# A change to a kernel

A Trainium2 kernel in Tile. Each change is traced through the code before it is run; then its result is given, and at the end why.

## The inputs

From the reference program:

~~~python
D_MODEL = 1024
BATCH = 1
SEQ = 512
DEPTH = 2
CHUNK = 64
N_A_LAYERS = DEPTH // 2
N_B_LAYERS = DEPTH - N_A_LAYERS
MLA_HEADS = 8
Q_LORA = 384
KV_LORA = 256
NOPE_DIM = 128
ROPE_DIM = 64
V_DIM = 128
ROPE_THETA = 10000.0
Q_BLOCK = 128
B_HEADS = 16
B_HEAD_DIM = 64
LEFT_CHUNKS = 8
BAND = (LEFT_CHUNKS + 1) * CHUNK
MAX_REL = 256
REL_TABLE = MAX_REL + CHUNK
D_FF = -(-8 * D_MODEL // (3 * 256)) * 256
EPS = 1e-6
DEPTH_2 = 1
N_HEADS = 8
HEAD_DIM = 64
N_KV_GROUPS = 2
HEADS_PER_GROUP = N_HEADS // N_KV_GROUPS
ATTN_WIDTH = N_HEADS * HEAD_DIM
KV_WIDTH = N_KV_GROUPS * HEAD_DIM
CMP_BLOCK = 32
CMP_STRIDE = 16
CMP_HIDDEN = 128
SEL_BLOCK = 64
SEL_TOP = 16
WINDOW = 512
Q_CHUNK = 64
FORCE_BONUS = 1.0e4
NEG_INF = -1.0e30
CONV_CH = 512
CONV_WIDTH = 31
FFN_DIM = 2816
FFN_CONV_WIDTH = 3
NORM_EPS = 1e-6
IN_SIZES = (ATTN_WIDTH, KV_WIDTH, KV_WIDTH, KV_WIDTH, KV_WIDTH, KV_WIDTH, KV_WIDTH,
            3 * N_HEADS, 2 * CONV_CH, 2 * D_MODEL)
N_IN = sum(IN_SIZES)
def setup_inputs(seed=0):
    out = dict(first_inputs(seed))
    for name, value in second_inputs(seed + 1).items():
        if name != "x":
            out[name + "_2"] = value
    return out
def setup_inputs(seed=0):
    import zlib
    import numpy as np
    out = dict(_drawn_inputs(seed))
    spreads = {}
    factors = {'norm1_g_2': 4.783,
     'cmp_pe_k_2': 8.0,
     'cmp_pe_v_2': 7.585,
     'cmp_k_w1_2': 5.377,
     'cmp_k_w2_2': 5.47,
     'conv_dw_b_2': 8.0,
     'conv_ln_g_2': 5.845,
     'conv_ln_b_2': 22.098,
     'norm2_g_2': 2.827,
     'ffn_dw_b_2': 7.447}
    for name, (base, spread) in spreads.items():
        noise = np.random.default_rng([zlib.crc32(name.encode()), seed]).standard_normal(out[name].shape)
        drawn = base * np.exp(spread * noise) if base else spread * noise
        out[name] = __import__('jax').numpy.asarray(drawn.astype(out[name].dtype))
    for name, factor in factors.items():
        out[name] = (out[name] * factor).astype(out[name].dtype)
    return out
~~~

## The kernel

This version passes the check below.

~~~python
import math
from contextlib import ExitStack
import concourse.bass as bass
import concourse.tile as tile
from concourse import mybir
from concourse.masks import make_identity
F32 = mybir.dt.float32
F32R = mybir.dt.float32r
I32 = mybir.dt.int32
AF = mybir.ActivationFunctionType
ALU = mybir.AluOpType
AX = mybir.AxisListType
PSUM = bass.MemoryType.PSUM
P = 128
S = 512
D = 1024
NT = S // P
NK = D // P
FF = 2816
NF = FF // P
EPS = 1e-6
NEG = -1.0e30
MLA_H, Q_LORA, KV_LORA, NOPE, ROPE, VD = 8, 384, 256, 128, 64, 128
B_H, HD = 16, 64
N_H, G, J = 8, 2, 4
NCMP = 32
CONV_CH, CONV_W = 512, 31
PAD = CONV_W - 1
class Net:
    def __init__(self, ctx, tc, A, out):
        self.tc, self.nc, self.A, self.out = tc, tc.nc, A, out
        pool = lambda name, **k: ctx.enter_context(tc.tile_pool(name=name, **k))
        self.const = pool("const", bufs=1)
        self.wp = pool("wp", bufs=1)
        self.xp = pool("xp", bufs=1)
        self.scrp = pool("scrp", bufs=1)
        self.smallp = pool("smallp", bufs=8)
        self.psp = pool("psp", bufs=1, space=PSUM)
        self.n = 0
        nc = self.nc
        self.ident = self.const.tile([P, P], F32, name="ident")
        make_identity(nc, self.ident)
        self.nhalf = self.const.tile([P, 1], F32, name="nhalf")
        nc.gpsimd.memset(self.nhalf, -0.5)
        self.X = [self.xp.tile([P, D], F32, name=f"X{t}") for t in range(NT)]
        self.xH = self.xL = None
    def nm(self, s):
        self.n += 1
        return f"{s}_{self.n}"
    def ps(self, tag):
        bufs = {"a": 3, "s": 2, "t": 2, "o": 1}[tag]
        return self.psp.tile([P, 512], F32, tag=tag, bufs=bufs, name=self.nm("ps" + tag))
    def scr(self, cols=512, dtype=F32):
        return self.scrp.tile([P, 512], dtype, tag="scr", bufs=6, name=self.nm("scr"))[:, :cols]
    def small(self, cols=1):
        return self.smallp.tile([P, 4], F32, tag="sm", bufs=24, name=self.nm("sm"))[:, :cols]
    def gain(self, src, cols=D):
        t = self.scrp.tile([P, D], F32, tag="gain", bufs=2, name=self.nm("gain"))
        self.nc.sync.dma_start(t[:, :cols], src.to_broadcast([P, cols]))
        return t
    def split(self, H, L, src, scale=None):
        if scale is not None:
            self.nc.scalar.activation(H, src, AF.Copy, scale=scale)
            self.nc.vector.scalar_tensor_tensor(L, src, scale, H.bitcast(F32), op0=ALU.mult, op1=ALU.subtract)
            return
        self.nc.scalar.copy(H, src)
        self.nc.vector.tensor_sub(L, src, H.bitcast(F32))
    def wload(self, src, shape, gains=None):
        nc = self.nc
        a, b = shape
        n = a * b
        raw = self.wp.tile([P, 1024], F32, tag="raw", bufs=2, name=self.nm("raw"))
        H = self.wp.tile([P, 1024], F32R, tag="wH", bufs=5, name=self.nm("wH"))
        L = self.wp.tile([P, 1024], F32R, tag="wL", bufs=5, name=self.nm("wL"))
        view = lambda t: t[:, :n].rearrange("p (a b) -> p a b", a=a)
        raw3, H3, L3 = view(raw), view(H), view(L)
        nc.sync.dma_start(raw3, src)
        if gains is None:
            self.split(H[:, :n], L[:, :n], raw[:, :n])
        else:
            for i in range(a):
                g = gains[:, i:i + 1]
                nc.scalar.activation(H3[:, i], raw3[:, i], AF.Copy, scale=g)
                nc.vector.scalar_tensor_tensor(
                    L3[:, i], raw3[:, i], g, H3[:, i].bitcast(F32), op0=ALU.mult, op1=ALU.subtract)
        return H3, L3
    def mm3(self, ps, sH, sL, mH, mL, first, last):
        nc = self.nc
        nc.tensor.matmul(ps, sH, mH, start=first, stop=False)
        nc.tensor.matmul(ps, sH, mL, start=False, stop=False)
        nc.tensor.matmul(ps, sL, mH, start=False, stop=last)
    def projT(self, items, nk, xH, xL, segs=((0, S),)):
        for lo, hi in segs:
            for ps, wH, wL in items:
                for k in range(nk):
                    self.mm3(ps[:, lo:hi], wH(k), wL(k), xH(k)[:, lo:hi], xL(k)[:, lo:hi], k == 0, k == nk - 1)
    def rstd(self, ms, more=0.0):
        r = self.small()
        self.nc.gpsimd.tensor_scalar(r, ms, more, EPS, op0=ALU.add, op1=ALU.add)
        self.nc.gpsimd.tensor_tensor(r, r, self.nhalf, op=ALU.pow)
        return r
    def new_xT(self):
        self.xH = self.xp.tile([P, NK, S], F32R, tag="xH", name=self.nm("xH"))
        self.xL = self.xp.tile([P, NK, S], F32R, tag="xL", name=self.nm("xL"))
    def xh(self, k):
        return self.xH[:, k]
    def xl(self, k):
        return self.xL[:, k]
    def prenorm(self, t, g):
        nc = self.nc
        tok = slice(t * P, (t + 1) * P)
        ms = self.small(2)
        for h in range(2):
            nc.scalar.activation(self.scr(), self.X[t][:, h * 512:(h + 1) * 512], AF.Square,
                                 scale=1.0 / 32, accum_out=ms[:, h:h + 1])
        r = self.rstd(ms[:, 0:1], ms[:, 1:2])
        for h in range(2):
            xn = self.scr()
            xs = self.X[t][:, h * 512:(h + 1) * 512]
            if g is None:
                nc.vector.tensor_scalar(xn, xs, r, None, op0=ALU.mult)
            else:
                nc.vector.scalar_tensor_tensor(xn, xs, r, g[:, h * 512:(h + 1) * 512], op0=ALU.mult, op1=ALU.mult)
            ps = self.ps("s")
            for k in range(4):
                nc.tensor.transpose(ps[:, k * P:(k + 1) * P], xn[:, k * P:(k + 1) * P], self.ident)
            ps4 = ps.rearrange("p (k c) -> p k c", k=4)
            self.split(self.xH[:, 4 * h:4 * h + 4, tok], self.xL[:, 4 * h:4 * h + 4, tok], ps4)
    def down(self, nk, sH, sL, src, on_half, on_done):
        nch = nk // 2
        tail = 3
        acc = [[self.ps(x) for x in ("s", "s", "t", "o")], None]
        def block(h, c, H, L, t):
            tok = slice(t * P, (t + 1) * P)
            for i in range(2):
                k = 2 * c + i
                ps = acc[h][t]
                self.nc.tensor.matmul(ps, sH(k)[:, tok], H[:, i], start=k == 0, stop=False)
                self.nc.tensor.matmul(ps, sH(k)[:, tok], L[:, i], start=False, stop=False)
                self.nc.tensor.matmul(ps, sL(k)[:, tok], H[:, i], start=False, stop=k == nk - 1)
        for c in range(nch):
            w = self.wload(src(0, c), (2, 512))
            for t in range(NT):
                block(0, c, *w, t)
        for t in range(NT):
            on_half(t, acc[0][t])
        acc[1] = [self.ps(x) for x in ("a", "a", "a", "t")]
        for c in range(nch - tail):
            w = self.wload(src(1, c), (2, 512))
            for t in range(NT):
                block(1, c, *w, t)
        ws = [self.wload(src(1, c), (2, 512)) for c in range(nch - tail, nch)]
        for t in range(NT):
            for i, w in enumerate(ws):
                block(1, nch - tail + i, *w, t)
            on_done(t, acc[0][t], acc[1][t])
    def down_norm(self, nk, sH, sL, src, post_g, then):
        nc = self.nc
        ms = [self.small(2) for t in range(NT)]
        post_g = self.gain(post_g)
        then = then()
        def sq(t, ps, i):
            nc.scalar.activation(self.scr(), ps, AF.Square, scale=1.0 / 32, accum_out=ms[t][:, i:i + 1])
        def done(t, p0, p1):
            sq(t, p1, 1)
            r = self.rstd(ms[t][:, 0:1], ms[t][:, 1:2])
            for h, ps in enumerate((p0, p1)):
                c = slice(h * 512, (h + 1) * 512)
                y = self.scr()
                nc.vector.scalar_tensor_tensor(y, ps, r, post_g[:, c], op0=ALU.mult, op1=ALU.mult)
                nc.gpsimd.tensor_tensor(self.X[t][:, c], self.X[t][:, c], y, op=ALU.add)
            then(t)
        self.down(nk, sH, sL, src, lambda t, ps: sq(t, ps, 0), done)
    def down_add(self, nk, sH, sL, src, then):
        nc = self.nc
        then = then()
        def half(t, ps, h=0):
            c = slice(h * 512, (h + 1) * 512)
            nc.vector.tensor_add(self.X[t][:, c], self.X[t][:, c], ps)
        def done(t, p0, p1):
            half(t, p1, 1)
            then(t)
        self.down(nk, sH, sL, src, half, done)
    def ffn(self, wa, wb, wd, fin, conv=None):
        nc = self.nc
        with self.tc.tile_pool(name=self.nm("ffn"), bufs=1) as fp:
            fH = fp.tile([P, NF, S], F32R, name=self.nm("fH"))
            fL = fp.tile([P, NF, S], F32R, name=self.nm("fL"))
            def finish(f, pa, pb):
                if conv is None:
                    s = self.scr()
                    nc.scalar.activation(s, pa, AF.Silu)
                    o = self.scr()
                    nc.vector.tensor_mul(o, s, pb)
                else:
                    us = []
                    for ps, c in ((pa, f), (pb, NF + f)):
                        u = self.scr()
                        nc.scalar.activation(u, ps, AF.Identity, scale=conv[:, c, 2:3], bias=conv[:, c, 3:4])
                        for d in (1, 2):
                            nc.vector.scalar_tensor_tensor(
                                u[:, d:], ps[:, :S - d], conv[:, c, 2 - d:3 - d], u[:, d:], op0=ALU.mult, op1=ALU.add)
                        us.append(u)
                    nc.scalar.activation(us[0], us[0], AF.Silu)
                    o = us[0]
                    nc.vector.tensor_mul(o, us[0], us[1])
                self.split(fH[:, f], fL[:, f], o)
            f = 0
            while f < NF:
                n = 2 if f == 0 else 1
                items, segs = [], ((0, 256), (256, 512)) if f == 0 else ((0, S),)
                for g in range(f, f + n):
                    for w in (wa, wb):
                        H, L = self.wload(w(g), (NK, P))
                        items.append((self.ps("t" if len(items) == 3 else "a"),
                                      lambda k, H=H: H[:, k], lambda k, L=L: L[:, k]))
                self.projT(items, NK, self.xh, self.xl, segs)
                for g in range(n):
                    finish(f + g, items[2 * g][0], items[2 * g + 1][0])
                f += n
            fin(NF, lambda k: fH[:, k], lambda k: fL[:, k], wd)
    def softmax_pv(self, ap, scores, bias, gate, pv, first, last):
        nc = self.nc
        mn, sm, rc = self.small(NT), self.small(NT), self.small(NT)
        s = []
        for i in range(NT):
            n = (i + 1) * P
            c = slice(i, i + 1)
            ps = self.ps("s")[:, :n]
            scores(i, ps)
            si = ap.tile([P, n], F32, tag=f"s{i}", bufs=2, name=self.nm("s"))
            nc.vector.tensor_tensor_reduce(si, ps, bias[:, S - n:], op0=ALU.add, op1=ALU.min, scale=1.0,
                                           scalar=-NEG, accum_out=mn[:, c])
            nc.scalar.activation(si, si, AF.Exp, scale=-1.0, bias=mn[:, c], accum_out=sm[:, c])
            nc.vector.reciprocal(rc[:, c], sm[:, c])
            if gate is None:
                nc.vector.tensor_scalar(si, si, rc[:, c], None, op0=ALU.mult)
            elif i == NT - 1:
                nc.vector.tensor_mul(rc[:, c], rc[:, c], gate(i))
                nc.scalar.activation(si, si, AF.Copy, scale=rc[:, c])
            else:
                nc.vector.tensor_scalar(si, si, rc[:, c], gate(i), op0=ALU.mult, op1=ALU.mult)
            s.append(si)
        for j in range(NT):
            n = S - j * P
            pt = self.ps("t")[:, :n]
            for i in range(j, NT):
                nc.tensor.transpose(pt[:, (i - j) * P:(i - j + 1) * P], s[i][:, j * P:(j + 1) * P], self.ident)
            pH = ap.tile([P, n], F32R, tag=f"pH{j}", name=self.nm("pH"))
            pL = ap.tile([P, n], F32R, tag=f"pL{j}", name=self.nm("pL"))
            self.split(pH, pL, pt)
            pv(j, pH, pL, j * P, first and j == 0, last and j == NT - 1)
    def stack_q(self, ap, ps, half, scale=1.0, bufs=4):
        nc = self.nc
        q = ap.tile([P, S], F32R, tag="qs", bufs=bufs, name=self.nm("qs"))
        r = slice(64 * half, 64 * half + 64)
        o = slice(64 - 64 * half, 128 - 64 * half)
        nc.scalar.activation(q[r], ps[r], AF.Copy, scale=scale)
        nc.vector.scalar_tensor_tensor(q[o], ps[r], scale, q[r].bitcast(F32), op0=ALU.mult, op1=ALU.subtract)
        return q
    def stack_k(self, ap, ps, half, bufs, dma=True):
        nc = self.nc
        kA = ap.tile([P, S], F32R, tag="kA", bufs=bufs, name=self.nm("kA"))
        kB = ap.tile([P, S], F32R, tag="kB", bufs=bufs, name=self.nm("kB"))
        r = slice(64 * half, 64 * half + 64)
        o = slice(64 - 64 * half, 128 - 64 * half)
        nc.scalar.copy(kA[r], ps[r])
        nc.vector.tensor_sub(kB[r], ps[r], kA[r].bitcast(F32))
        if dma:
            nc.gpsimd.dma_start(kA[o], kA[r])
            nc.gpsimd.dma_start(kB[o], kB[r])
        else:
            nc.scalar.copy(kA[o], ps[r])
            nc.vector.tensor_sub(kB[o], ps[r], kA[r].bitcast(F32))
        return kA, kB
    def scores64(self, q, kA, kB):
        nc = self.nc
        def f(i, ps):
            n = (i + 1) * P
            qi = q[:, i * P:(i + 1) * P]
            nc.tensor.matmul(ps, qi, kA[:, :n], start=True, stop=False)
            nc.tensor.matmul(ps, qi, kB[:, :n], start=False, stop=True)
        return f
    def pv64(self, po, v):
        nc = self.nc
        def f(j, pH, pL, lo, first, last):
            nc.tensor.matmul(po[:, lo:], v(j), pH, start=first, stop=False)
            nc.tensor.matmul(po[:, lo:], v(j), pL, start=False, stop=last)
        return f
    def merge64(self, po, o, half):
        nc = self.nc
        r = slice(64 * half, 64 * half + 64)
        x = slice(64 - 64 * half, 128 - 64 * half)
        nc.scalar.copy(o[r], po[x])
        return nc.vector.tensor_add(o[r], o[r], po[r])
    def rope_tables(self, ap):
        nc, A = self.nc, self.A
        n = NT * 32
        pos_i = ap.tile([P, NT], I32, name="pos_i")
        nc.sync.dma_start(pos_i, A["positions"])
        pos = ap.tile([P, NT], F32, name="pos")
        nc.vector.tensor_copy(pos, pos_i)
        inv = ap.tile([P, 32], F32, name="inv")
        nc.sync.dma_start(inv, A["inv_freq"].to_broadcast([P, 32]))
        ang = self.scr(n)
        for t in range(NT):
            nc.vector.tensor_scalar(ang[:, t * 32:(t + 1) * 32], inv, pos[:, t:t + 1], None, op0=ALU.mult)
        MAGIC = 12582912.0
        INV2PI = 1.0 / (2.0 * math.pi)
        C = (6.28125, 0.0019340515136718750, 2.0 * math.pi - 6.28125 - 0.0019340515136718750)
        res = []
        for name, quarter in (("cos", 0.25), ("sin", 0.0)):
            k = self.scr(n)
            r = ap.tile([P, n], F32, name="r" + name)
            nc.vector.tensor_scalar(k, ang, INV2PI, quarter, op0=ALU.mult, op1=ALU.add)
            nc.vector.tensor_scalar(k, k, MAGIC, None, op0=ALU.add)
            nc.vector.tensor_scalar(k, k, MAGIC, None, op0=ALU.subtract)
            nc.vector.scalar_tensor_tensor(r, k, -C[0], ang, op0=ALU.mult, op1=ALU.add)
            for c in C[1:]:
                nc.vector.scalar_tensor_tensor(r, k, -c, r, op0=ALU.mult, op1=ALU.add)
            if quarter:
                nc.vector.tensor_scalar(r, r, math.pi / 2, None, op0=ALU.add)
            nc.vector.tensor_scalar(r, r, -3.1415925, 3.1415925, op0=ALU.max, op1=ALU.min)
            nc.scalar.activation(r, r, AF.Sin)
            res.append(r.rearrange("p (t f) -> p t f", t=NT))
        return res
    def rope(self, dst, src, cos, sin, h):
        nc = self.nc
        bc = lambda a: a.unsqueeze(1).to_broadcast([P, h, 32])
        t1, t2 = src[:, :, 0:32], src[:, :, 32:64]
        m = self.scr(2 * h * 32).rearrange("p (s h f) -> p s h f", s=2, h=h)
        nc.vector.tensor_mul(dst[:, :, 0:32], t1, bc(cos))
        nc.vector.tensor_mul(dst[:, :, 32:64], t2, bc(cos))
        nc.vector.tensor_mul(m[:, 0], t2, bc(sin))
        nc.vector.tensor_mul(m[:, 1], t1, bc(sin))
        nc.vector.tensor_sub(dst[:, :, 0:32], dst[:, :, 0:32], m[:, 0])
        nc.vector.tensor_add(dst[:, :, 32:64], dst[:, :, 32:64], m[:, 1])
    def mla(self, post_g, then):
        nc, A = self.nc, self.A
        scale = -(NOPE + ROPE) ** -0.5
        with self.tc.tile_pool(name="mla", bufs=1) as ap:
            cos, sin = self.rope_tables(ap)
            gqkv = self.gain(A["mla_g"], Q_LORA + KV_LORA)
            mask = self.scrp.tile([P, D], F32, tag="gain", bufs=2, name="cmask")[:, :S]
            nc.gpsimd.memset(mask, 0.0)
            nc.gpsimd.memset(mask[0:64, S - 64:], -NEG)
            NC = 6
            cH = ap.tile([P, NC, S], F32R, name="cH")
            cL = ap.tile([P, NC, S], F32R, name="cL")
            w1 = [self.wload(A["mla_wa1"][c], (2, 512)) for c in range(4)]
            pa = []
            for t in range(NT):
                tok = slice(t * P, (t + 1) * P)
                p = self.ps("aaao"[t])
                for k in range(NK):
                    H, L = w1[k // 2]
                    self.mm3(p, self.xh(k)[:, tok], self.xl(k)[:, tok], H[:, k % 2], L[:, k % 2], k == 0, k == NK - 1)
                pa.append(p)
            w2 = [self.wload(A["mla_wa2"][c], (4, 192)) for c in range(2)]
            for t in range(NT):
                tok = slice(t * P, (t + 1) * P)
                p1, p2 = pa[t], self.ps("s")
                for k in range(NK):
                    H, L = w2[k // 4]
                    self.mm3(p2[:, :192], self.xh(k)[:, tok], self.xl(k)[:, tok], H[:, k % 4], L[:, k % 4],
                             k == 0, k == NK - 1)
                ms = self.small(4)
                j = self.scr()
                nc.scalar.activation(j[:, :384], p1[:, :384], AF.Square, scale=Q_LORA ** -0.5, accum_out=ms[:, 0:1])
                nc.scalar.activation(j[:, 384:512], p1[:, 384:], AF.Square, scale=1 / 16, accum_out=ms[:, 1:2])
                nc.scalar.activation(j[:, 0:128], p2[:, :128], AF.Square, scale=1 / 16, accum_out=ms[:, 2:3])
                rq, rk = self.rstd(ms[:, 0:1]), self.rstd(ms[:, 1:2], ms[:, 2:3])
                n1, n2 = self.scr(), self.scr(256)
                nc.vector.scalar_tensor_tensor(n1[:, :384], p1[:, :384], rq, gqkv[:, :384], op0=ALU.mult, op1=ALU.mult)
                nc.vector.scalar_tensor_tensor(n1[:, 384:], p1[:, 384:], rk, gqkv[:, 384:512], op0=ALU.mult, op1=ALU.mult)
                nc.vector.scalar_tensor_tensor(n2[:, :128], p2[:, :128], rk, gqkv[:, 512:640], op0=ALU.mult, op1=ALU.mult)
                kr = n2[:, 128:].rearrange("p (h f) -> p h f", h=2)
                self.rope(kr[:, 0:1], p2[:, 128:192].unsqueeze(1), cos[:, t], sin[:, t], 1)
                nc.vector.tensor_copy(kr[:, 1:2], kr[:, 0:1])
                for n, src, lo in ((4, n1, 0), (2, n2, 4)):
                    ps = self.ps("t")
                    for b in range(n):
                        nc.tensor.transpose(ps[:, b * P:(b + 1) * P], src[:, b * P:(b + 1) * P], self.ident)
                    self.split(cH[:, lo:lo + n, tok], cL[:, lo:lo + n, tok],
                               ps[:, :n * P].rearrange("p (b c) -> p b c", b=n))
            kA, kB = cH[:, 5], cL[:, 5]
            qr = ap.tile([P, MLA_H, S], F32R, name="qr")
            wr = [self.wload(A["mla_wqr"][:, 0:2], (2, 512)), self.wload(A["mla_wqr"][:, 2:3], (1, 512))]
            for t in range(NT):
                tok = slice(t * P, (t + 1) * P)
                p = self.ps("a")
                for k in range(3):
                    H, L = wr[k // 2]
                    self.mm3(p, cH[:, k, tok], cL[:, k, tok], H[:, k % 2], L[:, k % 2], k == 0, k == 2)
                rot = self.scr()
                self.rope(rot.rearrange("p (h f) -> p h f", h=8), p.rearrange("p (h f) -> p h f", h=8),
                          cos[:, t], sin[:, t], 8)
                ps = self.ps("t")
                for b in range(4):
                    nc.tensor.transpose(ps[:, b * P:(b + 1) * P], rot[:, b * P:(b + 1) * P], self.ident)
                ps4 = ps.rearrange("p (b c) -> p b c", b=4)
                for half in range(2):
                    r = slice(64 * half, 64 * half + 64)
                    o = slice(64 - 64 * half, 128 - 64 * half)
                    nc.scalar.activation(qr[r, half::2, tok], ps4[r], AF.Copy, scale=scale)
                    nc.vector.scalar_tensor_tensor(qr[o, half::2, tok], ps4[r], scale,
                                                   qr[r, half::2, tok].bitcast(F32), op0=ALU.mult, op1=ALU.subtract)
            self.new_xT()
            oH, oL = self.xH, self.xL
            for hp in range(MLA_H // 2):
                wq = self.wload(A["mla_wqn"][hp], (3, 256))
                wkv = self.wload(A["mla_wkv"][hp], (2, 512))
                qn, kn = [], []
                for e in range(2):
                    for w, nk, base, off, lst, tag in ((wq, 3, 0, e * 128, qn, "qn"), (wkv, 2, 3, e * 256, kn, "kn")):
                        p = self.ps("a")
                        self.projT([(p, lambda k: w[0][:, k, off:off + P], lambda k: w[1][:, k, off:off + P])], nk,
                                   lambda k: cH[:, base + k], lambda k: cL[:, base + k])
                        H = ap.tile([P, S], F32R, tag=tag + "H", bufs=2, name=self.nm(tag))
                        L = ap.tile([P, S], F32R, tag=tag + "L", bufs=2, name=self.nm(tag))
                        self.split(H, L, p, scale if lst is qn else None)
                        lst.append((H, L))
                v = [[ap.tile([P, NT, P], F32R, tag=tag, bufs=3, name=self.nm(tag)) for tag in ("vH", "vL")]
                     for e in range(2)]
                wv = [x.rearrange("p k (h c) -> p k h c", h=2)[:, :, :, 128:] for x in wkv]
                for t2 in range(2):
                    p = self.ps("a")
                    for t in (2 * t2, 2 * t2 + 1):
                        tok = slice(t * P, (t + 1) * P)
                        pp = p[:, (t % 2) * 256:(t % 2) * 256 + 256].rearrange("p (h c) -> p h c", h=2)
                        for k in range(2):
                            self.mm3(pp, cH[:, 3 + k, tok], cL[:, 3 + k, tok], wv[0][:, k], wv[1][:, k], k == 0, k == 1)
                    for e in range(2):
                        self.split(v[e][0][:, 2 * t2:2 * t2 + 2], v[e][1][:, 2 * t2:2 * t2 + 2],
                                   p.rearrange("p (t c) -> p t c", t=2)[:, :, e * 128:(e + 1) * 128])
                for e in range(2):
                    h = 2 * hp + e
                    vH, vL = v[e]
                    (qH, qL), (kH, kL) = qn[e], kn[e]
                    def scores(i, ps):
                        n, q = (i + 1) * P, slice(i * P, (i + 1) * P)
                        nc.tensor.matmul(ps, qr[:, h, q], kA[:, :n], start=True, stop=False)
                        nc.tensor.matmul(ps, qr[:, h, q], kB[:, :n], start=False, stop=False)
                        self.mm3(ps, qH[:, q], qL[:, q], kH[:, :n], kL[:, :n], False, True)
                    po = self.ps("o")
                    def pv(j, pH, pL, lo, first, last):
                        self.mm3(po[:, lo:], vH[:, j], vL[:, j], pH, pL, first, last)
                    self.softmax_pv(ap, scores, mask, None, pv, True, True)
                    self.split(oH[:, h], oL[:, h], po)
            self.new_xT()
            self.down_norm(MLA_H, lambda k: oH[:, k], lambda k: oL[:, k], lambda h, c: A["mla_wo"][h, c], post_g, then)
    def chunked(self, post_g, then):
        nc, A = self.nc, self.A
        with self.tc.tile_pool(name="chk", bufs=1) as ap:
            gk = ap.tile([P, NK], F32, name="gk")
            gq = ap.tile([P, NK], F32, name="gq")
            nc.sync.dma_start(gk, A["kv_src_g"])
            nc.sync.dma_start(gq, A["pre1_g"])
            oH = ap.tile([P, NK, S], F32R, name="o1H")
            oL = ap.tile([P, NK, S], F32R, name="o1L")
            for hq in range(B_H // 4):
                def load2(src, g):
                    w = [self.wload(src[hq, c], (4, 256), g[:, 4 * c:4 * c + 4]) for c in range(2)]
                    return (lambda k: w[k // 4][0][:, k % 4]), (lambda k: w[k // 4][1][:, k % 4])
                segs = ((0, 256), (256, 512)) if hq == 0 else ((0, S),)
                qk = []
                for src, g in ((A["wq1"], gq), (A["wk1"], gk)):
                    H, L = load2(src, g)
                    items = [(self.ps("a"), lambda k, e=e: H(k)[:, e * P:(e + 1) * P],
                              lambda k, e=e: L(k)[:, e * P:(e + 1) * P]) for e in range(2)]
                    self.projT(items, NK, self.xh, self.xl, segs)
                    if g is gq:
                        qk.append([self.stack_q(ap, items[e // 2][0], e % 2, -0.125) for e in range(4)])
                    else:
                        qk.append([self.stack_k(ap, items[e // 2][0], e % 2, 4) for e in range(4)])
                H, L = load2(A["wv1"], gk)
                v = ap.tile([P, NT, 4, P], F32R, tag="v", bufs=1, name=self.nm("v"))
                for t in range(NT):
                    tok = slice(t * P, (t + 1) * P)
                    p = self.ps("a")[:, :256]
                    for k in range(NK):
                        self.mm3(p, self.xh(k)[:, tok], self.xl(k)[:, tok], H(k), L(k), k == 0, k == NK - 1)
                    self.split(v[:, t, :, 0:64], v[:, t, :, 64:128], p.rearrange("p (h c) -> p h c", h=4))
                for e in range(4):
                    h = 4 * hq + e
                    bias = ap.tile([P, S], F32, tag="bias", bufs=2, name=self.nm("bias"))
                    nc.sync.dma_start(bias, A["rel"][h])
                    nc.scalar.activation(bias, bias, AF.Copy, scale=-1.0)
                    nc.gpsimd.memset(bias[0:64, S - 64:], -NEG)
                    po = self.ps("o")
                    self.softmax_pv(ap, self.scores64(qk[0][e], *qk[1][e]), bias, None,
                                    self.pv64(po, lambda j, e=e: v[:, j, e]), True, True)
                    if e % 2 == 0:
                        o = self.scr()
                    self.merge64(po, o, e % 2)
                    if e % 2:
                        self.split(oH[:, h // 2], oL[:, h // 2], o)
            self.new_xT()
            self.down_norm(NK, lambda k: oH[:, k], lambda k: oL[:, k], lambda h, c: A["wo1"][h, c], post_g, then)
    def compress(self, cp, st, w1s):
        nc = self.nc
        w1 = cp.tile([P, 16, P], F32, tag="w1", bufs=1, name=self.nm("w1"))
        nc.sync.dma_start(w1, w1s)
        ph = self.ps("s")
        for l in range(16):
            nc.tensor.matmul(ph[:, :96].rearrange("p (g n) -> p g n", g=G + 1), w1[:, l],
                             st[:, :, 2 * l:2 * l + 16 * 31 + 1:16], start=l == 0, stop=l == 15)
        b = self.small()
        nc.vector.tensor_copy(b, ph[:, 64:65])
        hid = cp.tile([P, 64], F32, tag="hid", bufs=2, name=self.nm("hid"))
        nc.scalar.activation(hid, ph[:, :64], AF.Gelu_apprx_tanh, bias=b)
        return hid
    def nsa_block(self, then):
        nc, A = self.nc, self.A
        with ExitStack() as es:
            op = es.enter_context(self.tc.tile_pool(name="nsa_o", bufs=1))
            o2 = [op.tile([P, S], F32, name=f"o2_{c}") for c in range(4)]
            cw = op.tile([P, 4, CONV_W + 3], F32, name="cw")
            z2 = op.tile([P, 4, S], F32, name="z2")
            zs = [op.tile([P, PAD + S], F32, tag="z", bufs=4, name=f"z{c}") for c in range(4)]
            att = ExitStack()
            ap = att.enter_context(self.tc.tile_pool(name="nsa", bufs=1))
            def tproj(c, segs=((0, S),)):
                w = self.wload(A["win_t"][c], (NK, P))
                p = self.ps("a")
                self.projT([(p, lambda k: w[0][:, k], lambda k: w[1][:, k])], NK, self.xh, self.xl, segs)
                return p
            TQ, TKC, TVC, TKS, TU, TGM = 0, 4, 5, 6, 7, 15
            dist = ap.tile([P, S], F32, name="dist")
            nc.gpsimd.iota(dist, pattern=[[1, S]], base=-384, channel_multiplier=-1,
                           allow_small_or_imprecise_dtypes=True)
            nc.gpsimd.affine_select(dist, dist, pattern=[[-1, S]], compare_op=ALU.is_ge, fill=NEG,
                                    base=384, channel_multiplier=1)
            distc = ap.tile([P, NT, NCMP], F32, name="distc")
            nc.gpsimd.iota(distc, pattern=[[-P, NT], [16, NCMP]], base=31, channel_multiplier=-1,
                           allow_small_or_imprecise_dtypes=True)
            nc.gpsimd.affine_select(distc, distc, pattern=[[P, NT], [-16, NCMP]], compare_op=ALU.is_ge, fill=NEG,
                                    base=-31, channel_multiplier=1)
            valid = ap.tile([P, NT], F32, name="valid")
            nc.gpsimd.memset(valid, 1.0)
            nc.gpsimd.affine_select(valid, valid, pattern=[[P, NT]], compare_op=ALU.is_ge, fill=0.0,
                                    base=-31, channel_multiplier=1)
            quad = ap.tile([P, J], F32, name="quad")
            nc.gpsimd.memset(quad, 0.0)
            for j in range(J):
                nc.gpsimd.memset(quad[32 * j:32 * j + 32, j:j + 1], 1.0)
            def glu(c):
                pa, pg = tproj(TU + c), tproj(TU + 4 + c)
                sg = self.scr()
                nc.scalar.activation(sg, pg, AF.Sigmoid)
                nc.gpsimd.memset(zs[c][:, :PAD], 0.0)
                nc.vector.tensor_mul(zs[c][:, PAD:], sg, pa)
            def conv(c):
                nc.vector.tensor_scalar(z2[:, c], zs[c][:, 0:S], cw[:, c, 0:1], cw[:, c, CONV_W:CONV_W + 1],
                                        op0=ALU.mult, op1=ALU.add)
                for w in range(1, CONV_W):
                    nc.vector.scalar_tensor_tensor(z2[:, c], zs[c][:, w:w + S], cw[:, c, w:w + 1], z2[:, c],
                                                   op0=ALU.mult, op1=ALU.add)
            kcd = ap.tile([P, G * NCMP], F32, name="kcd")
            vcp = ap.tile([P, G, J, P], F32R, name="vcp")
            nc.sync.dma_start(cw, A["conv_w"])
            with self.tc.tile_pool(name="cmp", bufs=1) as cp:
                sts = []
                first = ((0, 256), (256, 512))
                ws = [self.wload(A["win_t"][c], (NK, P)) for c in (TKC, TVC)]
                ps2 = [self.ps("a"), self.ps("a")]
                self.projT([(ps2[i], lambda k, w=w: w[0][:, k], lambda k, w=w: w[1][:, k]) for i, w in enumerate(ws)],
                           NK, self.xh, self.xl, first)
                for i in range(2):
                    st = cp.tile([P, G + 1, 528], F32, name=self.nm("st"))
                    nc.gpsimd.memset(st[:, :G, 511:], 0.0)
                    nc.gpsimd.memset(st[:, G], 0.0)
                    nc.sync.dma_start(st[:, G, 0:32:2], A[("cmp_pe_k", "cmp_pe_v")[i]])
                    for g in range(G):
                        src = ps2[i][64 * g:64 * g + 64]
                        nc.vector.tensor_copy(st[0:64, g, 0:512], src)
                        nc.scalar.copy(st[64:128, g, 0:511], src[:, 1:])
                    sts.append(st)
                glu(0)
                w2k = cp.tile([P, P], F32, name="w2k")
                for e in range(2):
                    nc.sync.dma_start(w2k[:, 64 * e:64 * e + 64], A["cmp_k_w2"])
                w2v = cp.tile([P, 64], F32, name="w2v")
                nc.sync.dma_start(w2v, A["cmp_v_w2"])
                hk = self.compress(cp, sts[0], A["cmp_k_w1"])
                hv = self.compress(cp, sts[1], A["cmp_v_w1"])
                p = self.ps("s")
                nc.tensor.matmul(p[:, :64], w2k, hk, start=True, stop=True)
                nc.vector.tensor_copy(kcd, p[:, :64])
                for g in range(G):
                    h4 = self.scr(P)
                    nc.vector.tensor_copy(h4.rearrange("p (j n) -> p j n", j=J),
                                          hv[:, g * 32:(g + 1) * 32].unsqueeze(1).to_broadcast([P, J, NCMP]))
                    p = self.ps("s")
                    nc.tensor.matmul(p[:, :64], h4, w2v, start=True, stop=True)
                    vq = self.scr(J * 64).rearrange("p (j c) -> p j c", j=J)
                    nc.vector.tensor_tensor(vq, p[:, :64].unsqueeze(1).to_broadcast([P, J, 64]),
                                            quad.unsqueeze(2).to_broadcast([P, J, 64]), op=ALU.mult)
                    self.split(vcp[:, g, :, 0:64], vcp[:, g, :, 64:128], vq)
            gates = ap.tile([P, NT, 24], F32, name="gates")
            vS = ap.tile([P, NT, G, P], F32R, name="vS")
            vW = ap.tile([P, NT, G, P], F32R, name="vW")
            wn = [self.wload(A["win_n"][c], (2, 408)) for c in range(4)]
            pkw = self.ps("s")
            for t in range(NT):
                tok = slice(t * P, (t + 1) * P)
                p = self.ps("a")
                for k in range(NK):
                    H, L = wn[k // 2]
                    self.mm3(p[:, :408], self.xh(k)[:, tok], self.xl(k)[:, tok], H[:, k % 2], L[:, k % 2],
                             k == 0, k == NK - 1)
                kw = self.scr(P)
                nc.vector.tensor_copy(kw, p[:, 128:256])
                nc.tensor.transpose(pkw[:, tok], kw, self.ident)
                for dst, lo in ((vS, 0), (vW, 256)):
                    self.split(dst[:, t, :, 0:64], dst[:, t, :, 64:128],
                               p[:, lo:lo + 128].rearrange("p (g c) -> p g c", g=G))
                nc.scalar.activation(gates[:, t], p[:, 384:408], AF.Sigmoid)
            kw_t = ap.tile([P, S], F32, name="kw_t")
            nc.vector.tensor_copy(kw_t, pkw)
            ks_t = ap.tile([P, S], F32, name="ks_t")
            nc.scalar.copy(ks_t, tproj(TKS))
            conv(0)
            with self.tc.tile_pool(name="att2", bufs=1) as tp:
                for g in range(G):
                    kS, kW = self.stack_k(tp, ks_t, g, 2, False), self.stack_k(tp, kw_t, g, 2, False)
                    q = []
                    pc = self.ps("s")
                    for pr in range(2):
                        p = tproj(TQ + 2 * g + pr)
                        for e in range(2):
                            q.append(self.stack_q(tp, p, e, -0.125))
                    for j in range(J):
                        for i in range(NT):
                            c = (i * J + j) * NCMP
                            nc.tensor.matmul(pc[:, c:c + NCMP], q[j][:, i * P:(i + 1) * P].bitcast(F32),
                                             kcd[:, g * NCMP:(g + 1) * NCMP], start=True, stop=True)
                    sc = self.scr()
                    sc4 = sc.rearrange("p (i j n) -> p i j n", i=NT, j=J)
                    pc4 = pc.rearrange("p (i j n) -> p i j n", i=NT, j=J)
                    for j in range(J):
                        nc.vector.scalar_tensor_tensor(sc4[:, :, j], distc, 2.0 ** -(4 * g + j + 1), pc4[:, :, j],
                                                       op0=ALU.mult, op1=ALU.subtract)
                    s16 = sc.rearrange("p (r n) -> p r n", n=NCMP)
                    mx = tp.tile([P, 16], F32, tag="mxc", bufs=2, name=self.nm("mxc"))
                    sm = tp.tile([P, 16], F32, tag="smc", bufs=2, name=self.nm("smc"))
                    bc = lambda a: a.unsqueeze(2).to_broadcast([P, 16, NCMP])
                    nc.vector.tensor_reduce(mx, s16, axis=AX.X, op=ALU.max)
                    nc.vector.tensor_sub(s16, s16, bc(mx))
                    nc.scalar.activation(sc, sc, AF.Exp)
                    nc.vector.tensor_reduce(sm, s16, axis=AX.X, op=ALU.add)
                    nc.vector.reciprocal(sm, sm)
                    sm4 = sm.rearrange("p (i j) -> p i j", i=NT)
                    nc.vector.tensor_mul(sm4, sm4, gates[:, :, 12 * g:12 * g + 12:3])
                    nc.vector.tensor_mul(sm4, sm4, valid.unsqueeze(2).to_broadcast([P, NT, J]))
                    nc.vector.tensor_mul(s16, s16, bc(sm))
                    pt = self.ps("t")
                    for i in range(NT):
                        nc.tensor.transpose(pt[:, i * P:(i + 1) * P], sc[:, i * P:(i + 1) * P], self.ident)
                    pcH, pcL = self.scr(dtype=F32R), self.scr(dtype=F32R)
                    self.split(pcH, pcL, pt)
                    for j in range(J):
                        h = 4 * g + j
                        alibi = tp.tile([P, S], F32, tag="alibi", bufs=2, name=self.nm("alibi"))
                        nc.scalar.activation(alibi, dist, AF.Copy, scale=-2.0 ** -(h + 1))
                        po = self.ps("o")
                        for n in range(2):
                            nc.tensor.matmul(po, vcp[:, g, j], (pcH, pcL)[n], start=n == 0, stop=False)
                        for br, kk, v in ((1, kS, vS), (2, kW, vW)):
                            self.softmax_pv(tp, self.scores64(q[j], *kk), alibi,
                                            lambda i: gates[:, i, 3 * h + br:3 * h + br + 1],
                                            self.pv64(po, lambda jj: v[:, jj, g]), False, br == 2)
                        last = self.merge64(po, o2[h // 2], j % 2)
                        if (g, j) in ((0, 0), (0, 2), (1, 0)):
                            c = 1 + g * 2 + j // 2
                            glu(c)
            att.close()
            yp = es.enter_context(self.tc.tile_pool(name="yp", bufs=1))
            half = lambda n: yp.tile([P, 4, S], F32R, tag="half", bufs=2, name=self.nm(n))
            oH, oL = half("oH"), half("oL")
            for c in range(4):
                self.split(oH[:, c], oL[:, c], o2[c])
            t2 = lambda n, dtype=F32: yp.tile([P, S], dtype, tag="t2", bufs=20, name=self.nm(n))
            def gate(c, n):
                gt = t2(n)
                nc.scalar.activation(gt, tproj(TGM + c), AF.Sigmoid)
                return gt
            def branch(gt, f, b, sH, sL):
                w = self.wload(A["wbr"][b, f], (4, P))
                p = self.ps("a")
                self.projT([(p, lambda k: w[0][:, k], lambda k: w[1][:, k])], 4,
                           lambda k: sH[:, k], lambda k: sL[:, k])
                nc.vector.tensor_mul(gt, gt, p)
            ma, gb = [], []
            for f in range(NK):
                ma.append(gate(f, "ga"))
                branch(ma[f], f, 0, oH, oL)
            for f in range(NK):
                gb.append(gate(NK + f, "gb"))
            with self.tc.issue_after(last.ins):
                for c in (1, 2, 3):
                    conv(c)
            zn = [op.tile([P, PAD + S], F32, tag="z", bufs=4, name=f"zn{t}")[:, :S] for t in range(NT)]
            yH, yL = half("yH"), half("yL")
            for t in range(NT):
                ps = self.ps("s")
                for c in range(4):
                    nc.tensor.transpose(ps[:, c * P:(c + 1) * P], z2[:, c, t * P:(t + 1) * P], self.ident)
                st = self.smallp.tile([P, 8], F32, tag="bn", bufs=4, name=self.nm("bn"))
                nc.vector.bn_stats(st[:, 0:6], ps)
                nc.vector.bn_aggr(st[:, 6:8], st[:, 0:6])
                r = self.rstd(st[:, 7:8])
                nc.vector.tensor_scalar(zn[t], ps, st[:, 6:7], r, op0=ALU.subtract, op1=ALU.mult)
            for c in range(4):
                ps = self.ps("t")
                for t in range(NT):
                    nc.tensor.transpose(ps[:, t * P:(t + 1) * P], zn[t][:, c * P:(c + 1) * P], self.ident)
                y = self.scr()
                nc.scalar.activation(y, ps, AF.Silu, scale=cw[:, c, CONV_W + 1:CONV_W + 2],
                                     bias=cw[:, c, CONV_W + 2:CONV_W + 3])
                self.split(yH[:, c], yL[:, c], y)
            m = []
            for f in range(NK):
                branch(gb[f], f, 1, yH, yL)
                nc.vector.tensor_add(gb[f], gb[f], ma[f])
                m.append((t2("mH", F32R), t2("mL", F32R)))
                self.split(*m[f], gb[f])
            self.new_xT()
            self.down_add(NK, lambda k: m[k][0], lambda k: m[k][1], lambda h, c: A["wout"][h, c], then)
    def run(self, stop=99):
        nc, A = self.nc, self.A
        stages = []
        for t in range(NT):
            for h in range(2):
                nc.sync.dma_start(self.X[t][:, h * 512:(h + 1) * 512], A["x"][t * P:(t + 1) * P, h * 512:(h + 1) * 512])
        self.new_xT()
        g = self.gain(A["attn_pre_g"][0:1])
        for t in range(NT):
            self.prenorm(t, g)
        def done():
            for t in range(NT):
                nc.sync.dma_start(self.out[t * P:(t + 1) * P], self.X[t])
        def norm_with(src):
            def start():
                g = None if src is None else self.gain(src)
                return lambda t: self.prenorm(t, g)
            return start
        nothing = lambda: lambda t: None
        row = lambda k, l: A[k][l:l + 1]
        self.mla(row("attn_post_g", 0), norm_with(row("ffn_pre_g", 0)) if stop > 0 else nothing)
        if stop <= 0:
            return done()
        ff = lambda l: (lambda f: A["w_gate"][l, f], lambda f: A["w_up"][l, f], lambda h, c: A["w_down"][l, h, c])
        def back(post_g, then):
            def fin(*a):
                self.new_xT()
                self.down_norm(*a, post_g, then)
            return fin
        self.ffn(*ff(0), back(row("ffn_post_g", 0), norm_with(None)))
        if stop <= 1:
            return done()
        self.chunked(row("attn_post_g", 1), norm_with(row("ffn_pre_g", 1)))
        if stop <= 2:
            return done()
        self.ffn(*ff(1), back(row("ffn_post_g", 1), norm_with(A["norm1_g"])))
        if stop <= 3:
            return done()
        self.nsa_block(norm_with(A["norm2_g"]))
        if stop <= 4:
            return done()
        cw = self.smallp.tile([P, 2 * NF, 4], F32, tag="fcw", bufs=1, name="ffn_cw")
        nc.sync.dma_start(cw, A["ffn_conv"])
        def final():
            fg = self.gain(A["final_g"])
            return lambda t: last(t, fg)
        def last(t, fg):
            ms = self.small(2)
            for h in range(2):
                nc.scalar.activation(self.scr(), self.X[t][:, h * 512:(h + 1) * 512], AF.Square,
                                     scale=1.0 / 32, accum_out=ms[:, h:h + 1])
            r = self.rstd(ms[:, 0:1], ms[:, 1:2])
            for h in range(2):
                c = slice(h * 512, (h + 1) * 512)
                y = self.scr()
                nc.vector.scalar_tensor_tensor(y, self.X[t][:, c], r, fg[:, c], op0=ALU.mult, op1=ALU.mult)
                nc.sync.dma_start(self.out[t * P:(t + 1) * P, c], y)
        self.ffn(lambda f: A["w_up2"][f], lambda f: A["w_up2"][NF + f], lambda h, c: A["w_down2"][h, c],
                 lambda *a: self.down_add(*a, final), conv=cw)
def layout(i):
    import numpy as np
    c = lambda a: np.ascontiguousarray(np.asarray(a))
    i = {k: np.asarray(v) for k, v in i.items()}
    def cols(w, n):
        K, M = w.shape
        return c(w.reshape(K // P, P, M // n, n).transpose(2, 1, 0, 3))
    def rows(w, k, n):
        K, M = w.shape
        return c(w.reshape(K // (k * P), k, P, M // n, n).transpose(3, 0, 2, 1, 4))
    o = {"x": c(i["x"][0])}
    o["positions"] = c(i["positions"].reshape(NT, P).T)
    o["inv_freq"] = (np.float32(1.0) / (10000.0 ** (np.arange(0, 64, 2) / 64)).astype(np.float32)).reshape(1, 32)
    for k in ("attn_pre_g", "attn_post_g", "ffn_pre_g", "ffn_post_g"):
        o[k] = c(i[k])
    o["pre1_g"] = c(i["attn_pre_g"][1].reshape(NK, P).T)
    o["kv_src_g"] = c(i["kv_src_g"].reshape(NK, P).T)
    o["mla_g"] = c(np.concatenate([i["mla_g_q"], i["mla_g_kv"]], axis=1))
    wa = i["mla_w_a"][0]
    o["mla_wa1"] = rows(wa[:, :512], 2, 512)[0]
    o["mla_wa2"] = rows(wa[:, 512:], 4, 192)[0]
    uq = i["mla_w_uq"][0].reshape(Q_LORA, MLA_H, NOPE + ROPE)
    o["mla_wqn"] = cols(uq[:, :, :NOPE].reshape(Q_LORA, -1), 256)
    o["mla_wqr"] = cols(uq[:, :, NOPE:].reshape(Q_LORA, -1), 512)[0]
    o["mla_wkv"] = cols(i["mla_w_ukv"][0], 512)
    o["mla_wo"] = rows(i["mla_w_o"][0], 2, 512)
    o["w_gate"] = np.stack([cols(w, P) for w in i["ffn_w_gate"]])
    o["w_up"] = np.stack([cols(w, P) for w in i["ffn_w_up"]])
    o["w_down"] = np.stack([rows(w, 2, 512) for w in i["ffn_w_down"]])
    o["wq1"] = c(rows(i["b_w_q"][0], 4, 256))
    o["wk1"] = c(rows(i["w_kv_shared"][:, :D], 4, 256))
    o["wv1"] = c(rows(i["w_kv_shared"][:, D:], 4, 256))
    o["wo1"] = rows(i["b_w_o"][0], 2, 512)
    rel = np.arange(P)[:, None] - np.arange(S)[None, :] + 384
    o["rel"] = c(i["b_rel_table"][0][:, np.clip(rel, -63, 256) + 63])
    o["norm1_g"] = c(i["norm1_g_2"])
    o["norm2_g"] = c(i["norm2_g_2"])
    o["final_g"] = c(i["final_g_2"].reshape(1, D))
    w = i["w_in_2"][0]
    o["win_t"] = cols(np.concatenate([w[:, 0:512], w[:, 512:768], w[:, 768:896], w[:, 1304:]], axis=1), P)
    o["win_n"] = rows(w[:, 896:1304], 2, 408)[0]
    for k in ("k", "v"):
        o[f"cmp_pe_{k}"] = c(i[f"cmp_pe_{k}_2"][0].reshape(16, P).T)
        o[f"cmp_{k}_w1"] = cols(i[f"cmp_{k}_w1_2"][0], P)[0]
        o[f"cmp_{k}_w2"] = c(i[f"cmp_{k}_w2_2"][0])
    o["conv_w"] = c(np.concatenate([i["conv_dw_w_2"][0], i["conv_dw_b_2"], i["conv_ln_g_2"], i["conv_ln_b_2"]])
                    .T.reshape(4, P, CONV_W + 3).transpose(1, 0, 2))
    o["wbr"] = np.stack([cols(i["w_attn_br_2"][0], P), cols(i["w_conv_br_2"][0], P)])
    o["wout"] = rows(i["w_out_2"][0], 2, 512)
    o["w_up2"] = cols(i["ffn_w_up_2"][0], P)
    o["ffn_conv"] = c(np.concatenate([i["ffn_dw_w_2"][0], i["ffn_dw_b_2"]]).T.reshape(2 * NF, P, 4).transpose(1, 0, 2))
    o["w_down2"] = rows(i["ffn_w_down_2"][0], 2, 512)
    return o
def kernel(**inputs):
    import numpy as np
    import concourse.bacc as bacc
    from concourse.bass_utils import run_bass_kernel_spmd
    arrays = {f"in_{k}_dram": v for k, v in layout(inputs).items()}
    nc = bacc.Bacc("TRN2", target_bir_lowering=False, num_devices=1)
    A = {k[3:-5]: nc.dram_tensor(k, v.shape, mybir.dt.from_np(v.dtype), kind="ExternalInput").ap()
         for k, v in arrays.items()}
    out = nc.dram_tensor("out_0_dram", (S, D), F32, kind="ExternalOutput").ap()
    with tile.TileContext(nc) as tc, ExitStack() as ctx:
        Net(ctx, tc, A, out).run()
    r = run_bass_kernel_spmd(nc, [arrays], core_ids=[0])
    return np.asarray(r.results[0]["out_0_dram"]).reshape(1, S, D)
~~~

## The check

Each version is built for the chip and then run in the instruction-level simulator with its race detector on. The run must end, and the outputs must be finite and agree with the reference within bounds. A version can fail by a data race, a semaphore race, a deadlock, NaN or inf, wrong values, a read of memory that it has not written, or a refusal by the build. The simulator fills memory that was never written with NaN and refuses most reads of bytes that still belong to an earlier tile. Tile gives a tile its slot at its first write; tiles of one tag take their slots in the order in which the code first writes them, while other ready work may be reordered; a deadlock over slots is found when the kernel is built.

## Change 1, to the kernel above

~~~diff
--- before.py
+++ after.py
@@ -26,6 +26,8 @@
 NCMP = 32
 CONV_CH, CONV_W = 512, 31
 PAD = CONV_W - 1
+BANKS = {"a": 2, "s": 2, "t": 2, "o": 2}
+ACC0, ACC1, FFN_PS = "sstt", "aaoo", "ao"
 class Net:
     def __init__(self, ctx, tc, A, out):
         self.tc, self.nc, self.A, self.out = tc, tc.nc, A, out
@@ -48,7 +50,7 @@
         self.n += 1
         return f"{s}_{self.n}"
     def ps(self, tag):
-        bufs = {"a": 3, "s": 2, "t": 2, "o": 1}[tag]
+        bufs = BANKS[tag]
         return self.psp.tile([P, 512], F32, tag=tag, bufs=bufs, name=self.nm("ps" + tag))
     def scr(self, cols=512, dtype=F32):
         return self.scrp.tile([P, 512], dtype, tag="scr", bufs=6, name=self.nm("scr"))[:, :cols]
@@ -129,7 +131,7 @@
     def down(self, nk, sH, sL, src, on_half, on_done):
         nch = nk // 2
         tail = 3
-        acc = [[self.ps(x) for x in ("s", "s", "t", "o")], None]
+        acc = [[self.ps(x) for x in ACC0], None]
         def block(h, c, H, L, t):
             tok = slice(t * P, (t + 1) * P)
             for i in range(2):
@@ -144,7 +146,7 @@
                 block(0, c, *w, t)
         for t in range(NT):
             on_half(t, acc[0][t])
-        acc[1] = [self.ps(x) for x in ("a", "a", "a", "t")]
+        acc[1] = [self.ps(x) for x in ACC1]
         for c in range(nch - tail):
             w = self.wload(src(1, c), (2, 512))
             for t in range(NT):
@@ -212,7 +214,7 @@
                 for g in range(f, f + n):
                     for w in (wa, wb):
                         H, L = self.wload(w(g), (NK, P))
-                        items.append((self.ps("t" if len(items) == 3 else "a"),
+                        items.append((self.ps(ACC1[len(items)] if n > 1 else FFN_PS[len(items)]),
                                       lambda k, H=H: H[:, k], lambda k, L=L: L[:, k]))
                 self.projT(items, NK, self.xh, self.xl, segs)
                 for g in range(n):
@@ -351,7 +353,7 @@
             pa = []
             for t in range(NT):
                 tok = slice(t * P, (t + 1) * P)
-                p = self.ps("aaao"[t])
+                p = self.ps(ACC1[t])
                 for k in range(NK):
                     H, L = w1[k // 2]
                     self.mm3(p, self.xh(k)[:, tok], self.xl(k)[:, tok], H[:, k % 2], L[:, k % 2], k == 0, k == NK - 1)
@@ -447,7 +449,6 @@
                         self.mm3(po[:, lo:], vH[:, j], vL[:, j], pH, pL, first, last)
                     self.softmax_pv(ap, scores, mask, None, pv, True, True)
                     self.split(oH[:, h], oL[:, h], po)
-            self.new_xT()
             self.down_norm(MLA_H, lambda k: oH[:, k], lambda k: oL[:, k], lambda h, c: A["mla_wo"][h, c], post_g, then)
     def chunked(self, post_g, then):
         nc, A = self.nc, self.A
@@ -695,7 +696,7 @@
             for f in range(NK):
                 ma.append(gate(f, "ga"))
                 branch(ma[f], f, 0, oH, oL)
-            for f in range(NK):
+            for f in range(NK - 2):
                 gb.append(gate(NK + f, "gb"))
             with self.tc.issue_after(last.ins):
                 for c in (1, 2, 3):
@@ -719,6 +720,8 @@
                 nc.scalar.activation(y, ps, AF.Silu, scale=cw[:, c, CONV_W + 1:CONV_W + 2],
                                      bias=cw[:, c, CONV_W + 2:CONV_W + 3])
                 self.split(yH[:, c], yL[:, c], y)
+            for f in range(NK - 2, NK):
+                gb.append(gate(NK + f, "gb"))
             m = []
             for f in range(NK):
                 branch(gb[f], f, 1, yH, yL)
~~~

### Trace

**Step 1. The hunks.**
- H1: new constants. `BANKS` gives a, s, t, o two slots each (8 banks, as before with 3+2+2+1). `ACC0="sstt"`, `ACC1="aaoo"`, `FFN_PS="ao"`.
- H2: `ps` takes `bufs` from `BANKS`.
- H3: `down` `acc[0]` uses s,s,t,t instead of s,s,t,o.
- H4: `down` `acc[1]` uses a,a,o,o instead of a,a,a,t.
- H5: `ffn` items use a,a,o,o for f=0 and a,o for later f.
- H6: `mla` `pa` uses a,a,o,o instead of a,a,a,o.
- H7: the second `self.new_xT()` in `mla` is removed (tags xH, xL, pool `xp`, bufs=1).
- H8: the early `gb` loop covers f=0..5.
- H9: `gb[6]`, `gb[7]` are made after the `yH`/`yL` loop (tags a, t2, wH, wL, raw).

**Step 2. Space and operands.** PSUM holds 8 tiles of [P,512] fp32, 2 KiB each, which is 8 banks. SBUF does not grow. No new operand kind appears: only tags and positions change.

**Step 3. H3/H4 in `down_add`.** `half(t, ps)` reads `acc[0][t]` in `on_half`, and `done` reads only p1. All four `acc[0]` tiles are released before the tail, so the `self.ps("s")` in `prenorm` finds free slots. Closed.

**Step 4. H3/H4 in `down_norm`.** `done` reads both halves: `for h, ps in enumerate((p0, p1))`. So `acc[0][t]` lives until `done(t)`. All eight accumulators are live from `acc[1]` onward: s,s,t,t and a,a,o,o, each within its two slots. The old layout gave t one tile in each half; the new one gives two to `acc[0]`.

Does `prenorm` inside `then(t)` find an s slot?
- t=0: `acc[0][0]` (s) is released by the `y` reads in `done(0)`. The h=0 tile takes it. The h=1 tile takes the same slot after the h=0 `split`, or the slot of `acc[0][1]` after `done(1)`.
- t=1 to 3: both s slots circulate.

The s part of `acc[0]` is `s,s` before and after. The release of `acc[0][1]` needs the tail matmuls of t=1 and the VectorE reads, and none of these needs an s tile. No cycle arises from PSUM slots here.

**Step 5. H7, what `xH` is.** In `mla`: `self.new_xT()` then `oH, oL = self.xH, self.xL`. The head outputs are written there by `self.split(oH[:, h], oL[:, h], po)`. With the later `new_xT` gone, `self.xH` is still `oH` when `down_norm` runs. `then` is `norm_with(row("ffn_pre_g", 0))`, so `prenorm` writes `self.xH[:, 4*h:4*h+4, tok]` into the tile the down matmuls read.

Question: does a matmul read columns that `prenorm` has already overwritten? `block` reads `sH(k)[:, tok]` and `sL(k)[:, tok]` with `tok = slice(t*P, (t+1)*P)`. `nk=8`, `nch=4`, `tail=3`.
- Half 0: c=0..3 for all t, before any `on_done`.
- Half 1 head: c=0 only, for all t.
- Tail, t=0: c=1,2,3 read columns 0:128 for k=2..7. Then `on_done(0)` writes columns 0:128 for k=0..7.
- Tail, t=1: reads 128:256, then writes 128:256.
- Tail, t=3: reads 384:512, then writes 384:512.

Every write follows, in program order, the last read of its own columns, and no later block reads them. The values are correct.

**Step 6. H7, ordering and slots.** The write of columns 0:128 has a true data chain behind it: `split` ← transpose ← `xn` ← `X[0]` add ← `y` ← stop matmul of `acc[1][0]`. The Trainium skill page "TensorE: Matmul & The Clock Gate" states that matmuls start and end in program order. All earlier reads of those columns are therefore complete, and Tile also tracks the write-after-read on the tile. Any coarser dependency points forward in program order, so by itself it cannot form a cycle. What goes away is the slot wait of a new xH tile on the release of `oH`. The first `ffn` reads `self.xh(k)`, and the four `prenorm` calls have rewritten all of it. The next `new_xT` in `back` waits for that tile's release after the ffn projections, which precede it.

**Step 7. H5.** For f=0, `len(items)` runs 0..3 and gives a,a,o,o. Four tiles are live across `segs`, two per tag. For f=2..21, `len(items)` is 0 or 1 and gives a,o. `finish` reads `items[0]`, `items[1]` and releases them. The segment (256,512) starts with `start=True` and clears the bank's bits after segment 0 has finished in that bank. The data stays in place, and this does not depend on the tag. The indices stay in range.

**Step 8. H6 and the remaining users of a with two slots.**
- `mla` `pa`: a,a,o,o, read in the next loop, which allocates only s and t. `w1` holds 4 of 5 wH slots. `w2[0]` takes the fifth and `w2[1]` waits for `w1[0]`, whose last reader is the t=3 group, which has an o slot of its own.
- `mla` hp loop: each `p` is split before the next. One or two are live.
- `chunked`: two `items` are live. The K pair waits for the `stack_q` reads of the Q pair, which come earlier in the code. The v tiles wait for `stack_k`. `qs` bufs=4 frees after the previous hq's heads.
- `nsa_block`: `ps2` holds both a slots and is read out by the `st` copies. `glu(0)` then needs two a slots, and `pa` is held until the `tensor_mul` that needs `pg`. Both are free once the copies finish, and the copies need no a tile.
- `glu(c)` inside the attention loop: the q `p` tiles were consumed by `stack_q`, and `softmax_pv` uses s, t and o only. Two slots suffice.
- `gate` then `branch`: each a tile is consumed by one activation or multiply.

No place needs three a tiles at once.

**Step 9. H8/H9.** `gate` calls `tproj`, which reads `self.xh`. Question: is that still the norm1 transpose at the new position? The next `self.new_xT()` in `nsa_block` stands after the `m` loop, so the tile is unchanged. `gb` is appended in the order 0..5, 6, 7, so `gb[f]` and `TGM + NK + f` (up to 30) match the old mapping.

t2 count against 20 slots: `ma` 8 plus `gb` 8 makes 16 before the `m` loop, as before.
- f=0: mH and mL are added, 18 live. `ma[0]` and `gb[0]` release after the add and the split, 16.
- f=7: 14 m tiles, `ma[7]`, `gb[7]` and 2 new ones, 18.

The first-write order is ma, gb, m in both versions. The moved gates' ScalarE neighbours are the `yH` split and the `m` split, on distinct tiles. Each moved `wload` holds one wH slot briefly. The `issue_after` block still contains only `conv`.

**Step 10. Weighing.** No fault was found. The riskiest new access is `prenorm` writing into `oH`/`oL` in place. It is closed by `tok = slice(t * P, (t + 1) * P)` in `block` and by `on_done` following the last block of that t. Second is the reduction of tag a to two slots, closed by the counts in step 8. A slot deadlock through scheduler reordering remains a small possibility that the printed lines do not show. The forecast is a pass.

Verdict before the run: it passes the check (chance of passing: 82 in 100).

### Result

The version passed the check.

## Why change 1 passed

A near version deadlocked:

~~~text
DeadlockException: Deadlock detected!
Tile gain_735_3899 (needed by I-3900, InstDMACopy from kernel.py::59) is waiting for a slot of tag 'gain' of pool 'scrp' (bufs=2); all of that tag's slots are held by gain_420_1887, gain_421_1889.
Tile wH_514_2309 (needed by I-2312, InstTensorCopy from kernel.py::66) is waiting for a slot of tag 'wH' of pool 'wp' (bufs=5); all of that tag's slots are held by wH_447_2028, wH_450_2058, wH_453_2064, wH_456_2070, wH_510_2302.
Tile pso_445_2026 (needed by I-2051, InstMatmult from kernel.py::138) is waiting for a slot of tag 'o' of pool 'psp' (bufs=1); all of that tag's slots are held by pso_425_1894.
[cut]
~~~

From that version to this one (the hunks that bear on the fault; 5 others are left out):

~~~diff
--- before.py
+++ after.py
@@ -27,4 +27,6 @@
 CONV_CH, CONV_W = 512, 31
 PAD = CONV_W - 1
+BANKS = {"a": 2, "s": 2, "t": 2, "o": 2}
+ACC0, ACC1, FFN_PS = "sstt", "aaoo", "ao"
 class Net:
     def __init__(self, ctx, tc, A, out):
@@ -49,5 +51,5 @@
         return f"{s}_{self.n}"
     def ps(self, tag):
-        bufs = {"a": 3, "s": 2, "t": 2, "o": 1}[tag]
+        bufs = BANKS[tag]
         return self.psp.tile([P, 512], F32, tag=tag, bufs=bufs, name=self.nm("ps" + tag))
     def scr(self, cols=512, dtype=F32):
@@ -130,5 +132,5 @@
         nch = nk // 2
         tail = 3
-        acc = [[self.ps(x) for x in "ssto"], None]
+        acc = [[self.ps(x) for x in ACC0], None]
         def block(h, c, H, L, t):
             tok = slice(t * P, (t + 1) * P)
@@ -145,5 +147,5 @@
         for t in range(NT):
             on_half(t, acc[0][t])
-        acc[1] = [self.ps(x) for x in "aaao"]
+        acc[1] = [self.ps(x) for x in ACC1]
         for c in range(nch - tail):
             w = self.wload(src(1, c), (2, 512))
~~~

The tightest place is `down_norm`. `done` reads both halves, `for h, ps in enumerate((p0, p1))`, so each `acc[0][t]` stays live until `acc[1][t]` is complete. The deciding rule comes from this code and the message: the tiles of a tag across both halves must not exceed its `bufs`. `ACC0`, `ACC1` = "sstt", "aaoo" put two tiles on each tag, and `BANKS` gives each tag two slots.

The near version had "ssto" and "aaao" with `"o": 1`, so two o tiles for one slot. The message shows `pso_445_2026` waiting on `pso_425_1894`. The name counter fits `acc[1][3]` and `acc[0][3]` of the first `down_norm`: gains 420 and 421, `acc[0]` 422 to 425, four `wload` calls 426 to 437, four `scr` 438 to 441, `acc[1]` 442 to 445. `acc[0][3]` is released only in `done` for t=3, which needs `acc[1][3]`, so the cycle closes. The gain and wH waits likely queue behind it. The build found this, so no program resulted.

"ssto" also stands in the original kernel, where "aaat" put the eighth tile on t's second slot.

The in-place `prenorm` write into `oH`/`oL` holds because `block` reads only `tok` columns and `on_done` follows the last block of that t. A chip run: not run.

The trace in hindsight. Step 4 decided it: eight live accumulators, s,s,t,t and a,a,o,o, two per tag against two slots. Steps 5 and 8 closed the in-place write and the smaller a tag.

Step 9 is false in "ScalarE neighbours are the `yH` split and the `m` split": after the `gb[7]` Sigmoid the next ScalarE instruction in the code is the wH copy in the `wload` of `branch`. The tiles are distinct, so the finding stands. Its counts of 16 and 30 recount correctly; 18 is an upper count, since the last read of `ma[f]` is the add, which precedes the first write of the two new m tiles.

Step 10 ranked the in-place write first, while the near version broke on the count of step 4. The build settles step 10's doubt about a slot deadlock. Step 6 leaned partly on unprinted Tile tracking.

To carry over. When PSUM tags or `bufs` are reassigned, list the tiles that one later reader needs together, such as both halves in `done`, and count them per tag against that tag's slots. When all of a tag's slots are held by tiles released only after the tag's next tile has been written, the build deadlocks.
